# A change to a kernel

A Trainium2 kernel in Tile. Each change is traced through the code before it is run; then its result is given, and at the end why.

## The inputs

From the reference program:

~~~python
D_MODEL = 1024
BATCH = 1
SEQ = 1024
DEPTH = 1
EXPAND = 2
D_INNER = EXPAND * D_MODEL
D_CONV = D_INNER // 2
D_RET = D_INNER - D_CONV
RET_HEADS = 4
RET_QK_DIM = 256
RET_V_DIM = D_RET // RET_HEADS
CONV_WIDTH = 31
CHUNK = 128
ROPE_BASE = 10000.0
NORM_EPS = 1e-6
N_IN = 3 * D_CONV + 2 * RET_HEADS * RET_QK_DIM + 2 * D_RET
_first_inputs = first_inputs
_narrow_inputs = first_inputs
CHUNK_2 = 64
D_MIX = D_MODEL
HEAD_DIM = 64
GROUP_W = D_MIX // 4
A_GROUPS = GROUP_W // HEAD_DIM
A_BLOCK = 128
B_HEADS = GROUP_W // HEAD_DIM
B_PREV_CHUNKS = 8
B_BAND = (B_PREV_CHUNKS + 1) * CHUNK_2
REL_CLIP = 128
C_HEADS = GROUP_W // HEAD_DIM
IDX_HEADS = 8
IDX_DIM = 64
TOPK_MAX = 256
Q_BLOCK = 128
T5_BUCKETS = 32
T5_MAX_DIST = 128
N_MEM = 256
M_HEADS = GROUP_W // HEAD_DIM
DEEPNORM_ALPHA = (2 * DEPTH) ** 0.25
DEEPNORM_BETA = (8 * DEPTH) ** -0.25
LN_EPS = 1e-5
D_IN = sum(SPLITS)
_first_inputs_2 = second_inputs
_narrow_inputs_2 = second_inputs
CHUNK_3 = 64
D_FF = 2816
def setup_inputs(seed=0):
    out = dict(first_inputs(seed))
    for name, value in second_inputs(seed + 1).items():
        if name != "x":
            out[name + "_2"] = value
    for name, value in third_inputs(seed + 2).items():
        if name != "x":
            out[name + "_3"] = value
    return out
def setup_inputs(seed=0):
    import zlib
    import numpy as np
    out = dict(_drawn_inputs(seed))
    spreads = {}
    factors = {}
    for name, (base, spread) in spreads.items():
        noise = np.random.default_rng([zlib.crc32(name.encode()), seed]).standard_normal(out[name].shape)
        drawn = base * np.exp(spread * noise) if base else spread * noise
        out[name] = __import__('jax').numpy.asarray(drawn.astype(out[name].dtype))
    for name, factor in factors.items():
        out[name] = (out[name] * factor).astype(out[name].dtype)
    return out
~~~

## The kernel

This version passes the check below. Parts that the changes do not touch are left out, as marked.

~~~python
import numpy as np
from collections import deque
from contextlib import ExitStack
import concourse.bass as bass
from concourse import mybir
F32 = mybir.dt.float32
F32R = mybir.dt.float32r
I32 = mybir.dt.int32
I8 = mybir.dt.int8
F16 = mybir.dt.float16
BF16 = mybir.dt.bfloat16
U16 = mybir.dt.uint16
# ... lines 13 to 17 left out
P = 128
T = 1024
H = 512
ALPHA = 2.0 ** 0.25
NEG = -1.0e30
def fm_slabs(w, cols=None):
    w = np.asarray(w)
    if cols is not None:
        w = w[:, cols]
    k, m = w.shape
    a = w.reshape(k // P, P, m // P, P).transpose(2, 1, 0, 3)
    return np.ascontiguousarray(a.reshape(m // P, P, k))
def tm_slabs(w, n, kg):
    w = np.asarray(w)
    k, m = w.shape
    a = w.reshape(k // (P * kg), kg, P, m // n, n).transpose(3, 0, 2, 1, 4)
    return np.ascontiguousarray(a.reshape(m // n, k // (P * kg), P, kg * n))
class Pack:
    def __init__(self):
        self.parts, self.at, self.n = [], {}, 0
    def add(self, name, arr2d):
        arr2d = np.ascontiguousarray(arr2d, dtype=np.float32)
        assert arr2d.shape[0] == P
        self.at[name] = (self.n, arr2d.shape[1])
        self.parts.append(arr2d)
        self.n += arr2d.shape[1]
# ... lines 44 to 89 left out
class K:
    def __init__(self, tc, I, packat, ctx):
        self.tc, self.nc, self.I, self.packat = tc, tc.nc, I, packat
        nc = tc.nc
        self.cp = ctx.enter_context(self.pool("cp"))
        self.wp = ctx.enter_context(self.pool("wp", 3))
        self.actp = ctx.enter_context(self.pool("actp"))
        self.dp = ctx.enter_context(tc.tile_pool(name="dp", bufs=1, space=DRAM))
        self.n = 0
        self.later = deque()
# ... lines 100 to 105 stand in the diff
        self.eps5 = self.cp.tile([P, 1], F32, tag="eps5", name="eps5")
        self.ones_ = self.cp.tile([P, P], F32, tag="ones", name="ones")
        nc.vector.memset(self.ones_, 1.0)
        nc.vector.memset(self.eps6, 1e-6)
        nc.vector.memset(self.eps5, 1e-5)
    def pool(self, name, bufs=1, space=None, side=None):
        kw = {} if space is None else {"space": space}
        return self.tc.tile_pool(name=name, bufs=bufs, side=side, reuse_waits="tile", **kw)
    def nm(self, s):
        self.n += 1
# ... lines 116 to 124 stand in the diff
    def cols(self, name, a=0, b=None):
        o, n = self.at[name]
        return self.pack[:, o + a:o + (n if b is None else b)]
    def act_half(self, h):
        return tuple(
# ... lines 130 to 150 left out
    def split(self, x, hi, lo, ehi, elo):
        nc = self.nc
        if ehi == "act":
            nc.scalar.activation(hi, x, AF.Copy)
        else:
            nc.gpsimd.tensor_scalar(hi, x, 1.0, 0.0, op0=ALU.mult, op1=ALU.add)
        e = nc.vector if elo == "dve" else nc.gpsimd
        e.tensor_tensor(lo, x, hi.bitcast(F32), op=ALU.subtract)
    def wslab(self, src):
        raw = self.wp.tile([P, 1024], F32, tag="wraw", name=self.nm("wr"), bufs=2)
        self.nc.sync.dma_start(raw, src)
        hi = self.wp.tile([P, 1024], F32R, tag="whi", name=self.nm("wh"))
        lo = self.wp.tile([P, 1024], F32R, tag="wlo", name=self.nm("wl"))
        self.split(raw, hi, lo, "act", "pool")
        return hi, lo
    def mm3(self, ps, l, r, first, last):
        mm = self.nc.tensor.matmul
        mm(ps, l[0], r[0], start=first, stop=False)
        mm(ps, l[0], r[1], start=False, stop=False)
        mm(ps, l[1], r[0], start=False, stop=last)
    def proj_fm(self, ps, w, act, n=8):
        for k in range(n):
            s = slice(k * P, (k + 1) * P)
            self.mm3(ps, (w[0][:, s], w[1][:, s]), (act[0][:, k, :], act[1][:, k, :]), k == 0, k == n - 1)
        self.tick(5.2)
        return ps
    def proj_tm(self, ps, ws, act, t):
        hf, o = t // 4, slice((t % 4) * P, (t % 4 + 1) * P)
        for kt in range(8):
            w = ws[kt // 4]
            s = slice((kt % 4) * 256, (kt % 4 + 1) * 256)
            self.mm3(ps, (act[hf][0][:, kt, o], act[hf][1][:, kt, o]), (w[0][:, s], w[1][:, s]), kt == 0, kt == 7)
        self.tick(2.6)
        return ps
    def rsqrt(self, out, src, eps, scale=1.0):
        self.nc.scalar.activation(out, src, AF.Sqrt, bias=eps, scale=scale)
# ... lines 187 to 195 left out
def ln_scales(k, pool, st, eps):
    nc = k.nc
    mv = pool.tile([P, 4], F32, tag="bnm", name=k.nm("bnm"), bufs=2)
    nc.vector.bn_aggr(mv[:, 0:2], st)
    k.rsqrt(mv[:, 2:3], mv[:, 1:2], eps)
    nc.vector.scalar_tensor_tensor(mv[:, 3:4], mv[:, 0:1], -1.0, mv[:, 2:3], op0=ALU.mult, op1=ALU.mult)
    return mv[:, 2:3], mv[:, 3:4]
class LnToAct:
# ... lines 204 to 208 left out
        self.tiles = {}
    def norm(self, pool, tok, x, st=None):
# ... lines 211 to 213 left out
        if self.scr is not None:
            nc.scalar.dma_start(self.scr[tok * P:(tok + 1) * P, :], x)
        self.tiles[tok] = x
        self.pool = pool
    def turn(self, psp, tag, half, tmp=None):
        k, nc = self.k, self.k.nc
        hi, lo = self.act[half] = k.act_half(half)
        for f in range(8):
# ... lines 222 to 226 left out
            nc.scalar.activation(hi[:, f, :], t2, AF.Copy)
            if f % 2:
                nc.gpsimd.tensor_tensor(lo[:, f, :], t2, hi[:, f, :].bitcast(F32), op=ALU.subtract)
            else:
                nc.vector.tensor_tensor(lo[:, f, :], t2, hi[:, f, :].bitcast(F32), op=ALU.subtract)
# ... lines 232 to 235 left out
    def turn_second(self, pst, wide, tmp, q):
# ... lines 237 to 241 left out
        def put(o, j, x):
            nonlocal n
            n += 1
            k.split(x, o[0][:, j, :], o[1][:, j, :], "act", "dve" if n % 4 == 0 else "pool")
# ... lines 246 to 267 left out
            d = tmp()
            minus(d, part(b22, j), B21, j)
            put(T4, j, d)
def block1(k, ln_of):
    tc, nc, I = k.tc, k.nc, k.I
    col = k.col
# ... lines 274 to 279 stand in the diff
    y_scr = k.dp.tile([8, P, T], F32, tag="y_scr", name="y_scr")
    a_scr = k.dp.tile([8, P, T], F32, tag="a_scr", name="a_scr")
    g_scr = k.dp.tile([8, P, T], F32, tag="g_scr", name="g_scr")
    u = [k.act_half(0), k.act_half(1)]
    half = lambda h: slice(h * H, (h + 1) * H)
    es = ExitStack()
    hc = es.enter_context(k.pool("hc"))
    pm = es.enter_context(k.pool("pm", 3, PSUM))
    px = es.enter_context(k.pool("px", 1, PSUM))
    with k.pool("st", side="right") as st:
# ... lines 290 to 293 left out
        def matvec(m, o):
            raw = st.tile([P, 1024], F32, tag="ada", name=k.nm("ada"), bufs=4)
            nc.sync.dma_start(raw, I["adaT"][m])
            return nc.vector.tensor_tensor_reduce(raw, raw, cr, 1.0, 0.0, op0=ALU.mult, op1=ALU.add, accum_out=o)
# ... lines 298 to 306 left out
        ssum = st.tile([P, T], F32, tag="ssum", name="ssum")
        for j in range(8):
            t = st.tile([P, T], F32, tag=f"x{j}", name=k.nm("xT"))
            nc.sync.dma_start(t, I["xT"][j])
            xT.append(t)
            sq = st.tile([P, T], F32, tag="sq", name=k.nm("sq"), bufs=2) if j else ssum
# ... lines 313 to 318 stand in the diff
        ws.append(k.wslab(I["w_conv"][1]))
        pss = px.tile([P, 8], F32, tag="rx", name="pss", bufs=2)
        for t in range(8):
            nc.tensor.matmul(pss[:, t:t + 1], ssum[:, t * P:(t + 1) * P], k.ones_[:, 0:1], start=True, stop=True)
        rt = st.tile([P, 8], F32, tag="rt", name="rt")
        k.rsqrt(rt, pss, k.eps6, 1.0 / 1024)
        R = st.tile([P, T], F32, tag="R", name="R")
        for h in range(2):
# ... lines 327 to 332 left out
            nc.scalar.activation(R[:, half(h)], pr, AF.Copy)
        pts = [pm.tile([P, H], F32, tag="mm", name=k.nm("pj")) for _ in range(3)]
        pts += [px.tile([P, H], F32, tag="sx", name=k.nm("pj"), bufs=3) for _ in range(3)]
        for j in range(8):
            if j:
                (nc.vector if j == 1 else nc.gpsimd).tensor_tensor(xT[j], xT[j], R, op=ALU.mult)
            if j < 6:
                mods.append(scale_shift(j + 2))
            sh, G = mods[j]
            for h in range(2):
                x = xT[j][:, half(h)]
                nc.scalar.activation(x, x, AF.Identity, bias=sh, scale=G)
                k.split(x, u[h][0][:, j, :], u[h][1][:, j, :], "act", "dve")
            s = slice(j * P, (j + 1) * P)
            for n in range(6):
                w, h = ws[n // 2], n % 2
                k.mm3(pts[n], (w[0][:, s], w[1][:, s]), (u[h][0][:, j, :], u[h][1][:, j, :]), j == 0, j == 7)
        for m in range(8):
            tc.keep_in_program_order(matvec(16 + m, gc[:, m:m + 1]))
        nc.vector.tensor_tensor(gc, gc, k.cols("ab", 16, 24), op=ALU.add)
    with es:
        hp = es.enter_context(k.pool("hp"))
# ... lines 355 to 360 left out
        def conv_pair(j, done=()):
# ... lines 362 to 364 left out
            def both(n):
# ... lines 366 to 368 left out
                else:
                    w = k.wslab(I["w_conv"][n])
                    for h in range(2):
                        yield h, unit(w, h)
            for h, ps in both(j):
                nc.scalar.activation(a[:, 30 + h * H:30 + (h + 1) * H], ps, AF.Copy)
# ... lines 375 to 394 left out
            for i in range(31):
                k.later.append((1.3, tap(i)))
        def rotary(which, hd, outs):
            ws = [k.wslab(I["w_qk"][which * 8 + hd * 2 + i]) for i in range(2)]
            for h in range(2):
                p1, p2 = unit(ws[0], h), unit(ws[1], h)
                s = half(h)
                cs, sn = rope[:, 0, s], rope[:, 1, s]
                hi = hp.tile([P, 2, H], F32R, tag=f"qk{which}h", name=k.nm("qh"), bufs=2)
                lo = hp.tile([P, 2, H], F32R, tag=f"qk{which}l", name=k.nm("ql"), bufs=2)
# ... lines 405 to 411 left out
                for i, t in ((0, t1), (1, t3)):
                    k.split(t, hi[:, i, :], lo[:, i, :], "act", "dve")
                outs.append((hi, lo))
                yield
        def head(hd):
# ... lines 417 to 427 left out
            ws = [k.wslab(I["w_v"][hd, g]) for g in range(2)]
            for t in range(8):
                ps = k.proj_tm(pm.tile([P, 256], F32, tag="mm", name=k.nm("pv")), ws, u, t)
                nc.scalar.activation(vh[:, t, :], ps, AF.Copy)
                nc.vector.tensor_tensor(vl[:, t, :], ps, vh[:, t, :].bitcast(F32), op=ALU.subtract)
            k.fill(1)
            wg = [k.wslab(I["w_rg"][hd * 2 + i]) for i in range(2)]
# ... lines 435 to 437 left out
            def S(n):
                ih, jt = steps[n]
                st = min(max(0, P * jt - H * ih), 256)
                jh, jo = jt // 4, slice((jt % 4) * P, (jt % 4 + 1) * P)
                ps = px.tile([P, H], F32, tag="sx", name=k.nm("s"), bufs=3)
                for i in range(2):
                    k.mm3(ps[:, st:], (kk[jh][0][:, i, jo], kk[jh][1][:, i, jo]),
# ... lines 445 to 450 left out
                k.split(sm[:, st:], sh[:, st:], sl[:, st:], "act", "dve")
                live[n] = (sh, sl, st)
            def Rm(n):
# ... lines 454 to 457 left out
                for vt in range(2):
                    s = slice(vt * P, (vt + 1) * P)
                    k.mm3(racc[ih][vt][:, st:], (vh[:, jt, s], vl[:, jt, s]), (sh[:, st:], sl[:, st:]),
                          jt == 0, jt == 4 * (ih + 1) - 1)
            r, q = {}, {}
            def gn_a(ih):
                r[ih] = [t2k("r"), t2k("r")]
                for i in range(2):
                    nc.scalar.activation(r[ih][i], racc[ih][i], AF.Copy)
# ... lines 467 to 516 left out
        for j in range(8):
            k.fillers.append(conv_pair(j, pts[4 * j:4 * j + 4]))
# ... lines 519 to 524 left out
    with ExitStack() as es:
        fp = es.enter_context(k.pool("fp"))
        pm = es.enter_context(k.pool("pm", 2, PSUM))
        po = es.enter_context(k.pool("po", 1, PSUM))
# ... lines 529 to 535 left out
        def conv_gates():
            for j in range(8):
                w = k.wslab(I["w_conv"][16 + j])
# ... lines 539 to 543 left out
        def row_gate():
            for n in range(2):
# ... lines 546 to 549 left out
                nc.scalar.activation(gate[:, half(n)], ps.rearrange("p a b -> p (a b)"), AF.Copy)
        def y_ret(h):
            out = []
            for j in range(8):
# ... lines 554 to 556 left out
                k.split(t, rr[:, 0, :], rr[:, 1, :], "act", "dve")
                out.append(rr)
            return out
        def out_part(pts, cb, kgs, yy, first, last):
            for n, kg in enumerate(kgs):
                w = k.wslab(I["w_out"][cb, kg])
# ... lines 563 to 565 left out
                for t in range(4):
                    o = slice(t * P, (t + 1) * P)
                    for i in range(4):
                        y = yy[kg % 2 * 4 + i]
                        ws = slice(i * 256, (i + 1) * 256)
                        k.mm3(pts[t // 2][:, t % 2, :], (y[:, 0, o], y[:, 1, o]), (w[0][:, ws], w[1][:, ws]),
# ... lines 572 to 574 left out
        k.fillers.append(conv_gates())
        d = []
        asum = lp.tile([P, T], F32, tag="as", name="asum")
        for j in range(8):
            t = fp.tile([P, T], F32, tag="d", name=k.nm("d"), bufs=8)
            nc.sync.dma_start(t, a_scr[j])
            d.append(t)
# ... lines 582 to 618 left out
        lpool = es.enter_context(k.pool("x4"))
        a = [k.act_half(0), k.act_half(1)]
        for h in range(2):
            for j in range(8):
                k.split(d[j][:, half(h)], a[h][0][:, j, :], a[h][1][:, j, :], "act", "dve")
        ln = ln_of()
        turn = None
        for h in range(2):
# ... lines 627 to 632 left out
            for j in range(8):
                w = k.wslab(I["conv_pw"][j])
# ... lines 635 to 639 left out
                k.split(g, y[:, 0, :], y[:, 1, :], "act", "dve")
                yc.append(y)
# ... lines 642 to 645 left out
            for cb in range(4):
# ... lines 647 to 652 left out
                c = slice(cb * 256, (cb + 1) * 256)
# ... lines 654 to 678 left out
def lay_block2(I):
# ... lines 680 to 688 left out
    pk.vec("b_fm", b[fm])
# ... lines 690 to 696 left out
    return pk, {
# ... lines 698 to 702 left out
        "memT": np.ascontiguousarray(mem.T.reshape(2, 4, P, 256).transpose(0, 2, 1, 3)).reshape(2, P, 1024),
        "wkm": fm_slabs(f("w_mem_kv")[0][:, :256]),
        "wvm": tm_slabs(f("w_mem_kv")[0][:, 256:], 256, 4)[0],
# ... lines 706 to 711 left out
class Attention:
# ... lines 713 to 718 left out
    def scores(self, q, kk, key0, nkb, bias):
# ... lines 720 to 727 left out
        ps = self.scp.tile([P, nbk, 512], F32, tag="sc", name=k.nm("sc"), bufs=self.sc_bufs)
        pv = ps[:, 0:nb, 0:wn]
        for b in range(nb):
            s = slice(key0 + b * wn, key0 + (b + 1) * wn)
            k.mm3(ps[:, b, 0:wn], q, (kk[0][:, s], kk[1][:, s]), True, True)
        sm = self.pool.tile([P, 4], F32, tag="sm", name=k.nm("sm"), bufs=8)
        ev = e[:, 0:w].rearrange("p (a b) -> p a b", a=nb)
        if bias is None:
            nc.vector.tensor_reduce(sm[:, 0:1], pv, axis=AX.XY, op=ALU.min)
            src = pv
        else:
            nc.vector.tensor_tensor_reduce(ev, pv, ev, 1.0, 3.0e38, op0=ALU.add, op1=ALU.min,
                                           accum_out=sm[:, 0:1])
            src = ev
        return e, ev, src, sm, nkb
    def exps(self, state):
        e, ev, src, sm, nkb = state
        self.k.nc.scalar.activation(ev, src, AF.Exp, bias=sm[:, 0:1], scale=-1.0, accum_out=sm[:, 2:3])
        return e, sm, nkb
    def turned(self, state):
# ... lines 748 to 750 left out
        for b0 in range(0, nkb, 4):
# ... lines 752 to 756 left out
            nc.scalar.activation(et[:, 0:n, :], pt[:, 0:n, :], AF.Copy)
            ets.append(et)
# ... lines 759 to 769 left out
    def run(self, units, rate):
        k, due = self.k, 0.0
        s, a, b = deque(), deque(), deque()
        def advance(most):
            if b:
                self.values(*b.popleft())
            if a:
                st, rest = a.popleft()
                b.append((self.turned(st), *rest))
            if len(s) > most:
                st, rest = s.popleft()
                a.append((self.exps(st), rest))
        for make in units:
            sa, va = make()
            s.append((self.scores(*sa), va))
# ... lines 785 to 790 left out
            k.fill(1)
            advance(0)
def block2(k, ln, op_cm, p1_cm, scr, ln_of):
    tc, nc, I = k.tc, k.nc, k.I
    mscr = k.dp.tile([T, T], F32, tag="mscr", name="mscr")
    f_scr = k.dp.tile([8, P, 384], F32, tag="f_scr", name="f_scr")
# ... lines 797 to 808 stand in the diff
    def two(t):
        return [t[:, i * 2048:(i + 1) * 2048].rearrange("p (a b) -> p a b", b=256) for i in range(2)]
    mps = ExitStack()
    mp = mps.enter_context(k.pool("mp"))
    mk = mp.tile([P, 2, 2, 256], F32R, tag="mk", name="mk")
    mv = mp.tile([P, 2, 256], F32, tag="mv", name="mv")
    pA_cm = k.pool("pmA", 1, PSUM)
    pA = pA_cm.__enter__()
    pB_cm = k.pool("pmB", 1, PSUM)
    pms = deque([pA, pB_cm.__enter__()])
# ... lines 819 to 850 stand in the diff
            for h in range(4):
                f = m1.tile([P, 384], F32, tag="f", name=k.nm("f"), bufs=8)
                rl = m1.tile([P, 257], F32, tag="rl", name=k.nm("rl"), bufs=4)
                nc.sync.dma_start(rl, I["b_relr"][h:h + 1, :].partition_broadcast(P))
                nc.gpsimd.memset(f[:, 0:127], 0.0)
                nc.gpsimd.tensor_scalar(f[:, 127:384], rl, rl[:, 0:1], -1.0, op0=ALU.subtract, op1=ALU.mult)
                src.append(f)
# ... lines 858 to 861 left out
            for h in range(4):
                ps = mmt((P, 384))
                nc.tensor.matmul(ps, t5[:, h:h + 1].to_broadcast([32, P]), oh, start=True, stop=True)
                f = m1.tile([P, 384], F32, tag="f", name=k.nm("f"), bufs=8)
                nc.scalar.activation(f, ps, AF.Copy, scale=-1.0)
                src.append(f)
            for n in range(8):
                nc.sync.dma_start(f_scr[n], src[n])
# ... lines 870 to 873 left out
    def put(dst, n, neg):
        def go(h, ps):
            if neg:
                nc.scalar.activation(dst[:, half(h)], ps, AF.Identity, bias=nb8[:, n:n + 1], scale=-0.125)
            else:
                nc.scalar.activation(dst[:, half(h)], ps, AF.Identity, bias=col("b_fm", n))
        return go
    def fm(n, sink):
        w = k.wslab(I["w2_fm"][n])
        for h in range(2):
            sink(h, k.proj_fm(mmt(), w, u[h]))
            yield
    def put_k(n, tmp, hi, lo):
        def go(h, ps):
            t = tmp[:, half(h)]
            nc.scalar.activation(t, ps, AF.Identity, bias=col("b_fm", n))
            k.split(t, hi[:, half(h)], lo[:, half(h)], "act", "pool")
        return go
    def pad_q(src, i):
        q = qpad[qn[0] % len(qpad)]
        qn[0] += 1
        for a in range(2):
            r = slice(a * 64, a * 64 + 64)
            nc.scalar.activation(q[r, a, 0, :], src[r, tok(i)], AF.Copy)
            nc.gpsimd.tensor_tensor(q[r, a, 1, :], src[r, tok(i)], q[r, a, 0, :].bitcast(F32), op=ALU.subtract)
# ... lines 899 to 903 left out
    def tm(pool, n, dst, func=None, bufs=2):
        br = row(pool, n * 256, bufs)
        ws = [k.wslab(I["w2_tm"][n, g]) for g in range(2)]
        for t in range(0, 8, 2):
            ps = mmt((P, 2, 256))
            for i in range(2):
                k.proj_tm(ps[:, i, :], ws, u, t + i)
            d = dst[:, t:t + 2, :]
            bb = br[:, None, :].to_broadcast([P, 2, 256])
            if k.later:
                nc.scalar.activation(d, ps, AF.Copy)
# ... lines 915 to 918 left out
                nc.scalar.activation(dst, dst, func)
            yield
    def spill(mixed, n):
        nc.sync.dma_start(mscr.rearrange("(t p) c -> p t c", p=P)[:, :, n * 256:(n + 1) * 256], mixed)
    ixs = ExitStack()
# ... lines 924 to 929 stand in the diff
    gens = [fm(4, put_k(4, iq[2], ikh, ikl)), fm(0, put(iq[0], 0, False)), fm(1, put(iq[1], 1, False))]
# ... lines 931 to 936 stand in the diff
        next(g)
    k.flush_later()
    op_cm.__exit__(None, None, None)
    p1_cm.__exit__(None, None, None)
    rs_ = ExitStack()
# ... lines 942 to 957 left out
    raw = ix.tile([P, 64], F32, tag="iwr", name="iwr")
    nc.sync.dma_start(raw, I["w2_iw"])
    iwh = ix.tile([P, 64], F32R, tag="iwh", name="iwh")
    iwl = ix.tile([P, 64], F32R, tag="iwl", name="iwl")
    k.split(raw, iwh, iwl, "pool", "pool")
    iwT = ix.tile([P, T], F32, tag="rl", name="iwT", bufs=2)
    for h in range(2):
        ps = mmt()
        for kt in range(8):
            s = slice(kt * 8, kt * 8 + 8)
            k.mm3(ps[0:8, :], (iwh[:, s], iwl[:, s]), (u[h][0][:, kt, :], u[h][1][:, kt, :]), kt == 0, kt == 7)
        nc.scalar.activation(iwT[0:8, half(h)], ps[0:8, :], AF.Identity, bias=col("b_iw")[0:8, :])
    ps = mmt((P, 8, 8))
    for t in range(2, 8):
        nc.tensor.transpose(ps[:, t, :], iwT[0:8, tok(t)], k.ident[0:8, 0:8])
    nc.vector.tensor_scalar(iw[:, 2:8, :], ps[:, 2:8, :], float(np.float32(8 ** -0.5)), None, op0=ALU.mult)
    g, mq = two(big())
# ... lines 975 to 977 left out
    k.fillers.append(tm(ix, 3, g, AF.Silu))
    search, masks = best_keys(k, tk, S)
    k.share = 0.8
    with k.pool("ixp", 3, PSUM) as ixp:
        for gi, grp in enumerate(KEY_GROUPS):
            for i in grp:
# ... lines 984 to 986 left out
                for pr in range(4):
                    qp = pad_q(iq[pr], i)
                    for a in range(2):
                        h = pr * 2 + a
                        ps = ixp.tile([P, 2, 512], F32, tag="ix", name=k.nm("ix"))
                        for b in range(nb):
                            s = slice(b * wn, (b + 1) * wn)
                            k.mm3(ps[:, b, 0:wn], (qp[:, a, 0, :], qp[:, a, 1, :]), (ikh[:, s], ikl[:, s]), True, True)
# ... lines 995 to 1007 left out
    with k.pool("sga") as sg, k.pool("scm", 1, PSUM) as scp, k.pool("trm", 1, PSUM) as trp:
        ug, v = two(big())
        def gating():
            wraw = sg.tile([P, 4, P], F32, tag="wsl", name="wsr")
            wh = sg.tile([P, 4, P], F32R, tag="wsh", name="wsh")
            nc.sync.dma_start(wraw, I["a_wsT"].rearrange("p (g i) -> p g i", g=4))
            nc.gpsimd.memset(wraw[64:128, :, 0:64], 0.0)
            nc.gpsimd.tensor_scalar(wh, wraw, 1.0, 0.0, op0=ALU.mult, op1=ALU.add)
            wl = sg.tile([P, 4, P], F32R, tag="wsl2", name="wsl")
            nc.gpsimd.tensor_tensor(wl, wraw, wh.bitcast(F32), op=ALU.subtract)
# ... lines 1018 to 1027 left out
            for b in range(2):
                vh = sg.tile([P, 4, 256], F32R, tag="vh", name=k.nm("vh2"))
                vl = sg.tile([P, 4, 256], F32R, tag="vl", name=k.nm("vl2"))
                for j in range(4):
# ... lines 1032 to 1036 left out
                    k.split(v[:, t, :], vh[:, j, :], vl[:, j, :], "act", "pool")
                if b == 0:
                    yield from tm(sg, 0, ug, AF.Gelu_apprx_tanh, 3)
                for g in range(4):
                    c = slice(g * 64, g * 64 + 64)
                    ps = mmt((P, 4, 64))
                    k.mm3(ps, (wh[:, g, :], wl[:, g, :]), (vh[:, :, c], vl[:, :, c]), True, True)
# ... lines 1044 to 1054 left out
        at = Attention(k, sg, scp, trp, 256, 6, 3, 3, 2)
        k.fillers.append(gating())
        def units():
            for pr in range(2):
                for i in range(8):
                    box = []
                    for a in range(2):
                        def make(pr=pr, i=i, a=a, box=box):
                            if a == 0:
                                box.append(pad_q(mq[pr], i))
                            qp, h = box[0], pr * 2 + a
                            c = slice(h * 64, h * 64 + 64)
                            return (((qp[:, a, 0, :], qp[:, a, 1, :]), (mk[:, pr, 0, :], mk[:, pr, 1, :]), 0, 2, None),
                                    (lambda b: mv[:, b, c], g[:, i, c]))
                        yield make
        at.run(units(), 0.42)
# ... lines 1071 to 1075 left out
    mask = {i: a1.tile([P, P * (i + 1)], BF16, tag=f"mk{i}", name=f"mask{i}") for i in range(8)}
# ... lines 1077 to 1081 left out
    def pair(base, pr, store):
        hi = a1.tile([P, T], F32R, tag="kh", name=k.nm("kh"), bufs=2)
        lo = a1.tile([P, T], F32R, tag="kl", name=k.nm("kl"), bufs=2)
        q = a1.tile([P, T], F32, tag="q", name=k.nm("q"), bufs=2)
        store[pr] = (hi, lo, q)
        yield from fm(base + 2 + pr, put_k(base + 2 + pr, q, hi, lo))
        yield from fm(base + pr, put(q, base + pr, True))
    sb, sc = {}, {}
    vb, gb = two(big())
# ... lines 1091 to 1098 left out
    pms.append(pA)
# ... lines 1100 to 1103 left out
    at = Attention(k, ae, scp, trp, T, 3, 3, 2, 1)
    def attention(which, pr, tiles, store, v, g):
        def one(i):
            b0 = max(0, i - 4) if which == 0 else 0
            box = []
            def make(a):
                h = pr * 2 + a
                hi, lo, q = store[pr]
                if a == 0:
                    box.append(pad_q(q, i))
# ... lines 1114 to 1129 left out
                c = slice(h * 64, h * 64 + 64)
                return (((qp[:, a, 0, :], qp[:, a, 1, :]), (hi, lo), b0 * P, i + 1 - b0, bias),
# ... lines 1132 to 1136 left out
    vc, gc = two(big())
    k.fillers.extend([tm(a1, 6, vc, None, 1), tm(a1, 7, gc, AF.Silu, 1)])
    at.run(attention(0, 0, (4, 0, 5, 1, 6, 2, 7, 3), sb, vb, gb), 0.5)
    k.drain()
    k.fillers.append(pair(9, 0, sc))
    at.run(attention(0, 1, (4, 0, 5, 1, 6, 2, 7, 3), sb, vb, gb), 0.25)
    k.drain()
    k.fillers.append(pair(9, 1, sc))
    at.run(attention(1, 0, (3, 0, 2, 1), sc, vc, gc), 0.5)
# ... lines 1146 to 1148 left out
    def turn_in(h, kt, src, pool):
        ps = pool.tile([P, H], F32, tag="tp", name=k.nm("tpm"), bufs=2)
        for t in range(4):
            nc.tensor.transpose(ps[:, tok(t)], src(t), k.ident)
        k.split(ps, m[h][0][:, kt, :], m[h][1][:, kt, :], "act", "dve")
# ... lines 1154 to 1164 left out
    k.fillers.append(turn_early())
    at.run(attention(1, 1, (3, 0, 2, 1), sc, vc, gc), 1.0)
    def rows4():
        t = big()
# ... lines 1169 to 1172 left out
    def residual(t, pool, tag, bufs=1):
# ... lines 1174 to 1178 left out
    def early():
# ... lines 1180 to 1188 left out
        yield from out_proj(k, mmt, m[0], "w2_out", range(4), lambda t, c, ps: nc.scalar.activation(h4[t][:, c], ps, AF.Copy))
# ... lines 1190 to 1194 left out
    k.fillers.append(early())
    order = [(pr, i) for i in (4, 7, 5, 6) for pr in range(2)]
    at.run((x for pr, i in order for x in attention(1, pr, (i,), sc, vc, gc)), 1.2)
# ... lines 1198 to 1202 left out
    gen = out_proj(k, mmt, m[1], "w2_out", range(4),
# ... lines 1204 to 1215 left out
    return ln2, es
def out_part(k, ps, m, ws, t, kts, first, last):
    o = slice(t * P, (t + 1) * P)
    kts = list(kts)
    for kt in kts:
        w = ws[kt // 4]
        s = slice(kt % 4 * 256, (kt % 4 + 1) * 256)
        k.mm3(ps, (m[0][:, kt, o], m[1][:, kt, o]), (w[0][:, s], w[1][:, s]),
              first and kt == kts[0], last and kt == kts[-1])
def out_proj(k, mmt, m, wname, cbs, sink):
    for cb in cbs:
        ws = [k.wslab(k.I[wname][cb, g]) for g in range(2)]
        c = slice(cb * 256, (cb + 1) * 256)
        for t in range(0, 4, 2):
            ps = mmt((P, 2, 256))
            for i in range(2):
                out_part(k, ps[:, i, :], m, ws, t + i, range(8), True, True)
# ... lines 1233 to 1236 left out
def best_keys(k, tk, S):
# ... lines 1238 to 1242 left out
    slot = {i: n for n, i in enumerate(i for g in KEY_GROUPS for i in g)}
# ... lines 1244 to 1247 left out
    def count(i, src, op, scalar, out):
        j = junk()
        nc.vector.tensor_scalar(j[:, 0:width[i]], src, scalar, 0.0, op0=op, op1=ALU.add, accum_out=out)
        return j
    def begin(gi, g):
# ... lines 1253 to 1258 left out
        for i in g:
            s, n = slot[i], float(width[i])
            nc.vector.tensor_scalar(kk[:, s:s + 1], ok[:, s:s + 1], 511.0 - n, n - 255.0, op0=ALU.mult, op1=ALU.add)
            nc.scalar.activation(S[i], S[i], AF.Copy, scale=sg[:, s:s + 1])
            nc.scalar.activation(S16[i].bitcast(BF16), S[i].bitcast(BF16)[:, 1::2], AF.Copy)
# ... lines 1264 to 1298 left out
    def end(i, mask):
# ... lines 1300 to 1303 left out
        nc.scalar.activation(S[i], S[i], AF.Copy, scale=sg[:, s:s + 1])
# ... lines 1305 to 1311 left out
    add = lambda cost, f, *a: k.later.append((cost, lambda: f(*a)))
# ... lines 1313 to 1357 left out
    }
def block3(k, ln, prev, scr, out):
    tc, nc, I = k.tc, k.nc, k.I
    half = lambda h: slice(h * H, (h + 1) * H)
    tok = lambda i: slice(i * P, (i + 1) * P)
# ... lines 1363 to 1368 stand in the diff
    pm_cm = k.pool("pm3", 2, PSUM)
    pm = pm_cm.__enter__()
    def mmt(shape=(P, H)):
        return pm.tile(list(shape), F32, tag="mm", name=k.nm("mm"))
    def fm(n, sink):
        w = k.wslab(I["w3_fm"][n])
        for h in range(2):
            sink(half(h), k.proj_fm(mmt(), w, u[h]))
            yield
    lb, olb, e0, e1 = (p3.tile([P, 4], F32, tag=t, name=t) for t in ("lb", "olb", "e0", "e1"))
    nc.vector.tensor_tensor(lb, cols("lb0"), cols("lb1"), op=ALU.max)
    nc.vector.tensor_tensor(e0, cols("lb0"), lb, op=ALU.subtract)
    nc.vector.tensor_tensor(e1, cols("lb1"), lb, op=ALU.subtract)
# ... lines 1382 to 1425 left out
    pwr = hf.tile([P, 512], F32, tag="on", name="pwr", bufs=2)
# ... lines 1427 to 1429 left out
    k.split(pwr, pwh, pwl, "pool", "pool")
    def values(n):
        v = hg.tile([P, 8, 256], F32, tag="v", name=k.nm("v3"))
        ws = [k.wslab(I["w3_i"][n, g]) for g in range(2)]
        for t in range(0, 8, 2):
            ps = mmt((P, 2, 256))
            for i in range(2):
                k.proj_tm(ps[:, i, :], ws, u, t + i)
            nc.scalar.activation(v[:, t:t + 2, :], ps, AF.Copy)
# ... lines 1439 to 1441 left out
    def pooled(g):
        x, c = ya[:, g, :], slice(g * P, (g + 1) * P)
        w = k.wslab(I["w3_fm"][g])
# ... lines 1445 to 1447 left out
        def mapped(h, hi, lo):
            ps = mmt()
            k.mm3(ps, (pwh[:, c], pwl[:, c]), (hi, lo), True, True)
            nc.scalar.activation(x[:, half(h)], ps, AF.Copy, scale=col("pool_scale3", g))
            nc.vector.tensor_copy(a[:, 16 + h * H:16 + h * H + H], x[:, half(h)])
        last = None
        for h in range(2):
            ps = k.proj_fm(mmt(), w, u[h])
# ... lines 1456 to 1458 left out
            k.split(ps, *last, "act", "dve")
# ... lines 1460 to 1466 left out
        nc.vector.tensor_tensor(hd, a[:, 16:32], cols("rcnt", g * 16, g * 16 + 16), op=ALU.mult)
# ... lines 1468 to 1470 left out
    def heads(pair, v, states, outputs):
        SC, tot = {}, {}
        for hd in pair:
            SC[hd] = hg.tile([P, 8, P], F32, tag="SC", name=k.nm("SC"), bufs=2)
            for b in range(2):
                ps = psc.tile([P, 4, P], F32, tag="sc", name=k.nm("sc"))
                for t in range(4):
                    o = tok(b * 4 + t)
# ... lines 1479 to 1484 left out
        for lev in range(7):
            h = 1 << lev
            nb = T // (2 * h)
            for hd in pair:
# ... lines 1489 to 1492 left out
                for t in range(8):
                    nc.tensor.matmul(ps[:, t, :], Kk[hd][:, tok(t)], q4[:, t * nb // 8:(t + 1) * nb // 8, 1, :],
                                     start=True, stop=True)
                if lev < 6:
                    dst = SC[hd].rearrange("p t (n two h) -> p (t n) two h", two=2, h=h)[:, :, 1, :]
                    dst = dst.rearrange("p (t n) h -> p t n h", t=8)
                    src = ps.rearrange("p t (n h) -> p t n h", h=h)
                    mv = mask[:, lev, :].rearrange("p (n h) -> p n h", h=h)[:, None]
                    nc.vector.copy_predicated(dst, mv.to_broadcast([P, 8, 64 // h, h]), src)
# ... lines 1502 to 1513 left out
        for hd in pair:
            e = slice(hd % 2 * P, (hd % 2 + 1) * P)
            kT = hg.tile([P, 7, P], F32, tag="kT", name=k.nm("kT"))
            S[hd] = hg.tile([P, 7, P], F32, tag="S", name=k.nm("S"), bufs=2)
            for n0, n1 in ((0, 4), (4, 7)):
                ps = ptp.tile([P, 4, P], F32, tag="kt", name=k.nm("kt"))
                for n in range(n0, n1):
                    nc.tensor.transpose(ps[:, n - n0, :], Kk[hd][:, tok(n)], k.ident)
                nc.scalar.activation(kT[:, n0:n1, :], ps[:, 0:n1 - n0, :], AF.Copy)
            k.fill(1)
            for n0, n1 in ((0, 4), (4, 7)):
                ps = ptp.tile([P, 4, P], F32, tag="kt", name=k.nm("st"))
# ... lines 1526 to 1534 left out
        for hd in pair:
            e = slice(hd % 2 * P, (hd % 2 + 1) * P)
            for b in range(2):
                pool, tag = (po, "o") if hd == pair[0] else (psc, "sc")
                ps = pool.tile([P, 4, P], F32, tag=tag, name=k.nm("o3"))
                for t in range(4):
                    n = b * 4 + t
                    nc.tensor.matmul(ps[:, t, :], SC[hd][:, n, :], v[:, n, e], start=True, stop=n == 0)
                    if n:
                        nc.tensor.matmul(ps[:, t, :], Q[hd][:, tok(n)], S[hd][:, n - 1, :], start=False, stop=True)
                st = hf.tile([P, 4], F32, tag="st", name=k.nm("st"), bufs=2)
                on = hf.tile([P, 4, P], F32, tag="on", name=k.nm("on"), bufs=2)
# ... lines 1547 to 1550 left out
                rows.append((hd, b, on))
# ... lines 1552 to 1557 left out
    def gated(hd, b, on):
        ps = ptp.tile([P, 4, P], F32, tag="kt", name=k.nm("ot"))
# ... lines 1560 to 1569 left out
    for g in (query(2), query(3)):
        k.fillers.append(g)
# ... lines 1572 to 1578 left out
    def split_m(h, j):
        k.split((ya if j < 4 else yo)[:, j % 4, half(h)], m[h][0][:, j, :], m[h][1][:, j, :], "act", "dve")
    def begin_out():
# ... lines 1582 to 1588 left out
        ws = [k.wslab(I["w3_out"][0, g]) for g in range(2)]
        pts = [mmt((P, 256)) for t in range(2)]
        for t in range(2):
            out_part(k, pts[t], m[0], ws, t, range(6), True, False)
        m.append((ws, pts))
    heads((2, 3), v, lambda: None, begin_out)
    ws, pts = m.pop()
# ... lines 1596 to 1605 left out
    for t in range(8):
        nc.sync.dma_start(acc[t], scr[tok(t), :])
    split_m(0, 6)
    split_m(0, 7)
    for t in range(4):
        scaled(nc.vector if t < 2 else nc.gpsimd, acc[t], g2, b2)
        k.later.append((2.6, lambda t=t: scaled(nc.vector, acc[4 + t], g2, b2)))
    for j in range(8):
        k.later.append((1.2, lambda j=j: split_m(1, j)))
# ... lines 1615 to 1618 left out
    for t in range(4):
        ps = pts[t] if t < 2 else mmt((P, 256))
        out_part(k, ps, m[0], ws, t, (6, 7) if t < 2 else range(8), t >= 2, True)
        add_to(t, slice(0, 256), ps)
    for _ in out_proj(k, mmt, m[0], "w3_out", range(1, 4), add_to):
# ... lines 1624 to 1632 left out
    gen = out_proj(k, mmt, m[1], "w3_out", range(4), add_half)
    for n in range(5):
        next(gen)
    for _ in ln.turn(ptp, "kt", 0):
# ... lines 1637 to 1646 left out
    fu = es.enter_context(k.pool("fu"))
# ... lines 1648 to 1657 left out
    def half_rows(w, b):
        ps = upt()
        slab, at = w
        for r in range(4):
            s = slice(at + r * P, at + (r + 1) * P)
            k.mm3(ps, (slab[0][:, s], slab[1][:, s]), (b[0][:, r, :], b[1][:, r, :]), r == 0, r == 3)
        return ps
    def add(o, a, b, op=ALU.add):
        nc.vector.tensor_tensor(o, a, b, op=op)
    def begin(f, w=None):
        w = w or k.wslab(I["w_up"][f])
# ... lines 1669 to 1671 left out
    def parts(pool, tag, raw, n, bufs):
        hi, lo = (pool.tile([P, n], F32R, tag=tag + x, name=k.nm(tag + x), bufs=bufs) for x in ("hi", "lo"))
        k.split(raw, hi, lo, "act", "pool")
        return hi, lo
    def weights(f):
        r1, r2 = (k.wp.tile([P, T], F32, tag="wraw", name=k.nm("wr"), bufs=2) for _ in range(2))
# ... lines 1678 to 1683 left out
        lo, hi = slice(0, H), slice(H, T)
        s1 = wx.tile([P, H], F32, tag="s1", name=k.nm("s1"))
        add(s1, r2[:, lo], r2[:, hi])
        nc.gpsimd.tensor_tensor(r2[:, lo], r1[:, lo], r2[:, lo], op=ALU.subtract)
# ... lines 1688 to 1762 left out
    def group(g):
        hi, lo = k.act_half(g % 2)
        hi, lo = (x.rearrange("p (f two) h -> p f (two h)", two=2) for x in (hi, lo))
# ... lines 1766 to 1770 left out
    def down_weights(g, n):
        at = sum(sizes[:g]) // 2
# ... lines 1773 to 1784 left out
    for g in range(len(sizes)):
        last = g == len(sizes) - 1
        if g:
            hi, lo = group(g)
        else:
            hi, lo = nxt[0]
        for n in range(2):
            ws = down_weights(g, n) if g or n else nxt[1]
            c = slice(n * H, (n + 1) * H)
            for t in range(8):
# ... lines 1795 to 1805 left out
                if last and n:
# ... lines 1807 to 1811 left out
                    else:
                        mv = accp.tile([P, 4], F32, tag="mv", name=k.nm("mv"), bufs=2)
# ... lines 1814 to 1819 left out
def lay(inputs):
    arrays, packs = {}, []
# ... lines 1822 to 1837 left out
def kernel(**inputs):
# ... lines 1839 to 1841 left out
    arrays, packat = lay(inputs)
# ... lines 1843 to 1852 left out
~~~

## The check

Each version is built for the chip and then run in the instruction-level simulator with its race detector on. The run must end, and the outputs must be finite and agree with the reference within bounds. A version can fail by a data race, a semaphore race, a deadlock, NaN or inf, wrong values, a read of memory that it has not written, or a refusal by the build. The simulator fills memory that was never written with NaN and refuses most reads of bytes that still belong to an earlier tile. Tile gives a tile its slot at its first write; tiles of one tag take their slots in the order in which the code first writes them, while other ready work may be reordered; a deadlock over slots is found when the kernel is built.

## Change 1, to the kernel above

~~~diff
--- before.py
+++ after.py
@@ -100,6 +100,7 @@
         self.credit = 0.0
         self.share = 0.0
         self.fillers = deque()
+        self.packs = {}
         self.ident = self.cp.tile([P, P], F32, tag="ident", name="ident")
         nc.scalar.dma_start(self.ident, I["ident"])
         self.eps6 = self.cp.tile([P, 1], F32, tag="eps6", name="eps6")
@@ -116,9 +117,16 @@
         return f"{s}_{self.n}"
     def load_pack(self, pool, b):
         src = self.I[f"pack{b}"]
-        self.pack = pool.tile([P, src.shape[1]], F32, tag=f"pack{b}", name=f"pack{b}")
-        self.nc.scalar.dma_start(self.pack, src)
-        self.at = self.packat[b]
+        self.packs[b] = pool.tile([P, src.shape[1]], F32, tag=f"pack{b}", name=f"pack{b}")
+        self.nc.scalar.dma_start(self.packs[b], src)
+    def second_pack(self):
+        nc = self.nc
+        self.load_pack(self.cp, 1)
+        o, n = self.packat[1]["b_fm"]
+        self.nb8 = self.cp.tile([P, n], F32, tag="nb8", name="nb8")
+        nc.gpsimd.tensor_scalar(self.nb8, self.packs[1][:, o:o + n], -0.125, 0.0, op0=ALU.mult, op1=ALU.add)
+    def use_pack(self, b):
+        self.pack, self.at = self.packs[b], self.packat[b]
     def col(self, name, j=0):
         o, n = self.at[name]
         return self.pack[:, o + j:o + j + 1]
@@ -274,6 +282,7 @@
     p1_cm = k.pool("p1", side="right")
     p1 = p1_cm.__enter__()
     k.load_pack(p1, 0)
+    k.use_pack(0)
     gc = p1.tile([P, 8], F32, tag="gc", name="gc")
     zrow = p1.tile([1, P], F32R, tag="zrow", name="zrow")
     nc.vector.memset(zrow.bitcast(F32), 0.0)
@@ -313,6 +322,7 @@
             nc.scalar.activation(sq, t, AF.Square)
             if j:
                 nc.vector.tensor_tensor(ssum, ssum, sq, op=ALU.add)
+        k.second_pack()
         mods = [scale_shift(0)]
         ws = [k.wslab(I["w_conv"][j]) for j in (0, 8)]
         mods.append(scale_shift(1))
@@ -797,12 +807,9 @@
     half = lambda h: slice(h * H, (h + 1) * H)
     tok = lambda i: slice(i * P, (i + 1) * P)
     es = ExitStack()
-    bp = es.enter_context(k.pool("bp"))
-    k.load_pack(bp, 1)
+    k.use_pack(1)
     col, cols = k.col, k.cols
-    o, n = k.at["b_fm"]
-    nb8 = bp.tile([P, n], F32, tag="nb8", name="nb8")
-    nc.gpsimd.tensor_scalar(nb8, cols("b_fm"), -0.125, 0.0, op0=ALU.mult, op1=ALU.add)
+    nb8 = k.nb8
     vg = es.enter_context(k.pool("vg"))
     def big():
         return vg.tile([P, 4096], F32, tag="vg", name=k.nm("vg"), bufs=2)
@@ -819,32 +826,40 @@
     def mmt(shape=(P, H)):
         pms.rotate(1)
         return pms[0].tile(list(shape), F32, tag="mm", name=k.nm("mm"))
-    with k.pool("m0") as m0:
-        ms = []
-        for g in range(2):
-            raw = m0.tile([P, 1024], F32, tag="mr", name=k.nm("mr"))
-            nc.sync.dma_start(raw, I["memT"][g])
-            mh = m0.tile([P, 1024], F32R, tag=f"mh{g}", name=k.nm("mh"))
-            ml = m0.tile([P, 1024], F32R, tag=f"ml{g}", name=k.nm("ml"))
-            k.split(raw, mh, ml, "act", "pool")
-            ms.append([x.rearrange("p (a b) -> p a b", b=256) for x in (mh, ml)])
-        for j in range(2):
-            w = k.wslab(I["wkm"][j])
-            ps = mmt((P, 256))
-            for kt in range(8):
-                s = slice(kt * P, (kt + 1) * P)
-                m = ms[kt // 4]
-                k.mm3(ps, (w[0][:, s], w[1][:, s]), (m[0][:, kt % 4, :], m[1][:, kt % 4, :]), kt == 0, kt == 7)
-            k.split(ps, mk[:, j, 0, :], mk[:, j, 1, :], "act", "dve")
-        ws = [k.wslab(I["wvm"][g]) for g in range(2)]
-        for t in range(2):
-            ps = mmt((P, 256))
-            for kt in range(8):
-                w, m = ws[kt // 4], ms[kt // 4]
-                s = slice((kt % 4) * 256, (kt % 4 + 1) * 256)
-                k.mm3(ps, (m[0][:, kt % 4, tok(t)], m[1][:, kt % 4, tok(t)]), (w[0][:, s], w[1][:, s]),
-                      kt == 0, kt == 7)
-            nc.scalar.activation(mv[:, t, :], ps, AF.Copy)
+    def memory():
+        with k.pool("m0") as m0:
+            def slab(src):
+                raw = m0.tile([P, 1024], F32, tag="wr", name=k.nm("wr"))
+                nc.sync.dma_start(raw, src)
+                hi, lo = (m0.tile([P, 1024], F32R, tag=t, name=k.nm(t)) for t in ("wh", "wl"))
+                k.split(raw, hi, lo, "act", "pool")
+                return hi, lo
+            ms = []
+            for g in range(2):
+                raw = m0.tile([P, 1024], F32, tag="wr", name=k.nm("mr"))
+                nc.sync.dma_start(raw, I["memT"][g])
+                mh = m0.tile([P, 1024], F32R, tag=f"mh{g}", name=k.nm("mh"))
+                ml = m0.tile([P, 1024], F32R, tag=f"ml{g}", name=k.nm("ml"))
+                k.split(raw, mh, ml, "act", "pool")
+                ms.append([x.rearrange("p (a b) -> p a b", b=256) for x in (mh, ml)])
+            for j in range(2):
+                w = slab(I["wkm"][j])
+                ps = mmt((P, 256))
+                for kt in range(8):
+                    s = slice(kt * P, (kt + 1) * P)
+                    m = ms[kt // 4]
+                    k.mm3(ps, (w[0][:, s], w[1][:, s]), (m[0][:, kt % 4, :], m[1][:, kt % 4, :]), kt == 0, kt == 7)
+                k.split(ps, mk[:, j, 0, :], mk[:, j, 1, :], "act", "dve")
+            ps = [mmt((P, 256)) for t in range(2)]
+            for g in range(2):
+                w, m = slab(I["wvm"][g]), ms[g]
+                for t in range(2):
+                    for kt in range(4):
+                        s = slice(kt * 256, (kt + 1) * 256)
+                        k.mm3(ps[t], (m[0][:, kt, tok(t)], m[1][:, kt, tok(t)]), (w[0][:, s], w[1][:, s]),
+                              g + kt == 0, g + kt == 4)
+            for t in range(2):
+                nc.scalar.activation(mv[:, t, :], ps[t], AF.Copy)
     def tables(Bn, T5):
         with k.pool("m1") as m1:
             src = []
@@ -924,6 +939,7 @@
     ix = ixs.enter_context(k.pool("ix"))
     ikh = ix.tile([P, T], F32R, tag="ikh", name="ikh")
     ikl = ix.tile([P, T], F32R, tag="ikl", name="ikl")
+    big()
     iqt = big()
     iq = [iqt[:, j * T:(j + 1) * T] for j in range(4)]
     u = ln.act
@@ -931,6 +947,7 @@
     with k.pool("tp0", 1, PSUM) as tp0:
         for g in gens:
             next(g)
+        memory()
         for _ in ln.turn(tp0, "tp", 1):
             pass
     for g in gens:
@@ -1363,6 +1380,7 @@
     es = ExitStack()
     p3 = es.enter_context(k.pool("p3", side="right"))
     k.load_pack(p3, 2)
+    k.use_pack(2)
     col, cols = k.col, k.cols
     hgs = ExitStack()
     hq = hgs.enter_context(k.pool("hq", side="right"))
~~~

### Trace

**Step 1. The hunks in order.**
- `__init__`: adds the dict `self.packs`.
- `load_pack`: stores the tile in `self.packs[b]` and no longer sets `self.pack` or `self.at`. New `second_pack` puts tags `pack1` and `nb8` in pool `cp`. New `use_pack` sets the two names.
- block1 start: `k.use_pack(0)` after the load.
- block1, after the squares loop: `k.second_pack()`.
- block2 start: pool `bp` goes, `k.use_pack(1)` and `nb8 = k.nb8` come.
- memory code: becomes `memory()`, with its own `slab` (tags `wr`, `wh`, `wl` in `m0`). The value loop now runs g outside t, with two PSUM tiles open.
- before `iqt`: a bare `big()`, tag `vg`, two slots.
- tp0 block: `memory()` runs after the first `next(g)` calls.
- block3: `k.use_pack(2)`.

**Step 2. Pack names.** Could `col` read the wrong pack? In block1 `k.load_pack(p1, 0)` is followed at once by `k.use_pack(0)`. `second_pack` calls `load_pack(self.cp, 1)`, which now writes only `self.packs[1]`, so `self.pack` stays pack 0 for `k.cols("ab", 16, 24)` and the remaining `scale_shift` calls. The switch to pack 1 stands where `k.load_pack(bp, 1)` stood, so a deferred closure that looks `col` up late meets the same pack as it did before. Block3 loads and selects pack 2 in adjacent lines. All three printed callers are covered.

**Step 3. `second_pack` itself.** Who writes the bytes that `nb8` reads? `self.nc.scalar.dma_start(self.packs[b], src)` fills the whole tile, and `nc.gpsimd.tensor_scalar(self.nb8, self.packs[1][:, o:o + n], -0.125, 0.0, ...)` reads a slice of it. Both are SBUF operands, so the Trainium skill's bar on GpSimd touching PSUM is not reached. `o, n` come from `self.packat[1]["b_fm"]`, the table that `use_pack` installs later, and `lay(inputs)` fills it before any block runs. The value is still -0.125 times `b_fm`. Tile tracks the DMA write and the GpSimd read, so the semaphore is generated.

May `cp` take a new tag while later pools are open? `wp` is opened in `__init__`, and its tag `wraw` appears in `wslab` calls made inside `st`, so a pool accepts tags late. The tiles stay in `cp` to the end, which covers every `put` that reads `nb8[:, n:n + 1]`. The pack's width is in left-out lines; the resulting space growth cannot be totalled.

**Step 4. Removal of `bp`.** Its two printed users were `load_pack` and `nb8`, both replaced. Its `o, n` locals have no printed reader in block2: `put` and `fm` take `n` as a parameter. Whether a left-out line names `bp` is not visible.

**Step 5. `m0` slots.** The pool has one buffer per tag. Order of first writes to `wr`: memT 0, memT 1, wkm 0, wkm 1, wvm 0, wvm 1. Each is read by `k.split(raw, hi, lo, "act", "pool")`: ScalarE copies to hi, then GpSimd computes raw minus hi. The slot frees after that subtraction.

Could `wh`/`wl` jam? wkm 0 is split into them, 24 matmuls use them, then wkm 1 needs the slot and waits for those matmuls, which wait on nothing newer. For the values, g=0 uses its slab for t=0 and t=1 before `slab(I["wvm"][1])` is called. No slab is needed after its successor starts. The four memory tiles have separate tags `mh0`, `ml0`, `mh1`, `ml1`, so they survive to the last g. No cycle forms.

**Step 6. PSUM in the value loop.** `ps = [mmt((P, 256)) for t in range(2)]`: `pms.rotate(1)` precedes each allocation and `pms` starts as the deque of pA and pB, so the two tiles come from different pools, each padded to one bank. Is any third `mm` tile requested while both are open? `slab` and `mm3` contain no `tick` and no `fill`, so no deferred work enters. Earlier tiles in those pools belong to `wkm` (released by their splits) and to the fm sinks.

Flags: g=0, kt=0 gives `g + kt == 0`, start true. Middle: g=0, kt=3 gives 3, neither flag; g=1, kt=0 gives 1, neither. End: g=1, kt=3 gives 4, stop true on the third matmul of `mm3`. Each t sees one start and one stop.

The Trainium skill says on its PSUM page that a `first_mm` clears the whole bank's bits on its quadrants, which would break two interleaved groups in one bank. Here t=1's start falls in the other bank, so t=0's partial sums survive. Only the interleaving of the two groups differs: kt runs 0..3 with `ms[0]`, then 0..3 with `ms[1]`. The old index `(kt % 4) * 256` with `ws[kt // 4]` equals `kt * 256` with slab g. The values match.

**Step 7. Moved position.** Does anything read `mk` or `mv` before `memory()`? The printed readers are in `units()`, far later. The gens are each suspended after their first half, with sinks already issued; `memory` does not touch `u`, so half 1 being unturned does not matter. `m0` opens and closes inside the call, with no tick inside, so pool nesting stays last-in first-out. `tok`, `mk`, `mv` and `mmt` are bound by then.

**Step 8. The bare `big()`.** Could it hold a `vg` slot for ever? If it did, `iqt` would take the other and `g, mq = two(big())` would wait behind the index scores with only one slot. A slot is given at first write, and this tile has no writer, so it takes none. The order among written `vg` tiles is unchanged, and nothing reads the dummy, so no unwritten bytes are read. A builder objection to a tile without accesses is not shown by any printed line.

**Step 9. Space at the new place.** `m0` holds 3 × 4 KiB for `wr`, `wh`, `wl` plus 4 × 4 KiB, 28 KiB, against 20 KiB before. It now stands beside `ix` (`ikh`, `ikl` 8 KiB, `rl` 8 KiB, the small `iwr`, `iwh`, `iwl`, and tags in left-out lines) and beside the pools closed only after this block. `vg` is 32 KiB and was open before too. The other pools' contents are partly unseen, so no total against roughly 208 KiB can be formed. This stays a possible refusal.

**Step 10. Weighing.** No fault follows from the printed lines. The riskiest new access is the pair of accumulators open together, closed by `pms.rotate(1)` over two pools and the flags `g + kt == 0` and `g + kt == 4`. What remains is a refusal for space from `m0` beside `ix`, or a left-out `bp` user. The forecast is that the version will pass.

Verdict before the run: it passes the check (chance of passing: 73 in 100).

### Result

The version passed the check.

## Why change 1 passed

A near version deadlocked:

~~~text
DeadlockException: Deadlock detected!
Tile wh_1124_8762 (needed by I-8764, InstActivation from kernel.py::162) is waiting for a slot of tag 'whi' of pool 'wp' (bufs=3); all of that tag's slots are held by wh_1106_8649, wh_1110_8683, wh_1114_8715.
Tile wr_1131_8826 (needed by I-8827, InstDMACopy from kernel.py::169) is waiting for a slot of tag 'wraw' of pool 'wp' (bufs=2); all of that tag's slots are held by wr_1123_8760, wr_1127_8793.
Tile ix_1196_9365 (needed by I-9366, InstMatmult from kernel.py::176) is waiting for a slot of tag 'ix' of pool 'ixp' (bufs=3); all of that tag's slots are held by ix_1190_9340, ix_1192_9347, ix_1194_9358.
[cut]
~~~

From that version to this one:

~~~diff
--- before.py
+++ after.py
@@ -829,7 +829,13 @@
     def memory():
         with k.pool("m0") as m0:
+            def slab(src):
+                raw = m0.tile([P, 1024], F32, tag="wr", name=k.nm("wr"))
+                nc.sync.dma_start(raw, src)
+                hi, lo = (m0.tile([P, 1024], F32R, tag=t, name=k.nm(t)) for t in ("wh", "wl"))
+                k.split(raw, hi, lo, "act", "pool")
+                return hi, lo
             ms = []
             for g in range(2):
-                raw = m0.tile([P, 1024], F32, tag="mr", name=k.nm("mr"))
+                raw = m0.tile([P, 1024], F32, tag="wr", name=k.nm("mr"))
                 nc.sync.dma_start(raw, I["memT"][g])
                 mh = m0.tile([P, 1024], F32R, tag=f"mh{g}", name=k.nm("mh"))
@@ -838,5 +844,5 @@
                 ms.append([x.rearrange("p (a b) -> p a b", b=256) for x in (mh, ml)])
             for j in range(2):
-                w = k.wslab(I["wkm"][j])
+                w = slab(I["wkm"][j])
                 ps = mmt((P, 256))
                 for kt in range(8):
@@ -845,13 +851,14 @@
                     k.mm3(ps, (w[0][:, s], w[1][:, s]), (m[0][:, kt % 4, :], m[1][:, kt % 4, :]), kt == 0, kt == 7)
                 k.split(ps, mk[:, j, 0, :], mk[:, j, 1, :], "act", "dve")
-            ws = [k.wslab(I["wvm"][g]) for g in range(2)]
+            ps = [mmt((P, 256)) for t in range(2)]
+            for g in range(2):
+                w, m = slab(I["wvm"][g]), ms[g]
+                for t in range(2):
+                    for kt in range(4):
+                        s = slice(kt * 256, (kt + 1) * 256)
+                        k.mm3(ps[t], (m[0][:, kt, tok(t)], m[1][:, kt, tok(t)]), (w[0][:, s], w[1][:, s]),
+                              g + kt == 0, g + kt == 4)
             for t in range(2):
-                ps = mmt((P, 256))
-                for kt in range(8):
-                    w, m = ws[kt // 4], ms[kt // 4]
-                    s = slice((kt % 4) * 256, (kt % 4 + 1) * 256)
-                    k.mm3(ps, (m[0][:, kt % 4, tok(t)], m[1][:, kt % 4, tok(t)]), (w[0][:, s], w[1][:, s]),
-                          kt == 0, kt == 7)
-                nc.scalar.activation(mv[:, t, :], ps, AF.Copy)
+                nc.scalar.activation(mv[:, t, :], ps[t], AF.Copy)
     def tables(Bn, T5):
         with k.pool("m1") as m1:
~~~

The place that could most easily have broken is `memory()` running between `next(g)` and the second loop over `gens`. By then `fm(4, ...)`, `fm(0, ...)` and `fm(1, ...)` have each called `k.wslab` and stopped at `yield`, so each still holds a `whi` and a `wlo` tile for its second half. Tag `whi` of `wp` has three slots.

The near version called `k.wslab(I["wkm"][j])` there. Counting `nm` calls (three per slab, one per `mmt`, six for the two memory slabs), the holders `wh_1106`, `wh_1110` and `wh_1114` are the three generators' slabs. `wh_1124` is the first `wkm` slab, a fourth request. `wr_1123` and `wr_1127` are the two `wkm` raws, so `wr_1131`, the first `wvm` raw, waits too.

The holders are read again only in second halves. Likely those halves cannot overtake, because their `mm` PSUM tiles are first written after `memory()`'s.

This version's `slab` takes `wr`, `wh` and `wl` from `m0`, so `wp` gets no request there. One buffer per tag suffices because g is outermost, so each slab is finished before the next. The two open accumulators sit in pA and pB by `pms.rotate(1)`. The deciding rule, slots held until the last reader and first writes in tag order, comes from the stated Tile rules and the message.

On a chip. No chip run of this version is shown, and a pass in the simulator leaves that open.

The trace in hindsight. The forecast was right. Step 5 decided it: each `m0` slab is used up before its successor, and step 6 closed the two open groups. The trace never asked what `k.wslab` would have met there, although step 7 noted the suspended generators; the three held `whi` slots, the reason for `slab`, went unnamed. The pass settles the doubts of steps 4, 8 and 9: no left-out user of `bp` fails the build, the bare `big()` is accepted, and 28 KiB of `m0` beside `ix` fits. Steps 3, 4 and 9 leaned on left-out lines for the pack width, `bp` and space.

To carry over. When code is moved between the steps of suspended generators, count the pool slots they still hold for their later halves against `bufs` before letting the moved code draw on the same tags.
